# A change to a kernel

A Trainium2 kernel in raw Bass. Each change is traced through the code before it is run; then its result is given, and at the end why.

## The inputs

From the reference program:

~~~python
D_MODEL = 1024
BATCH = 1
SEQ = 1024
DEPTH = 1
DEC_BATCH = 8
DEC_SEQ = 1
PAST_LEN = 8192
PAGE_SIZE = 128
CONV_DIM = D_MODEL // 2
CONV_GROUPS = 8
CONV_WIDTH = 3
N_HEADS = 8
V_HEAD_DIM = (D_MODEL - CONV_DIM) // N_HEADS
QK_NOPE_DIM = 64
QK_ROPE_DIM = 32
Q_RANK = 384
KV_RANK = 256
MIX_DIM = CONV_DIM + N_HEADS * V_HEAD_DIM
IN_DIM = 3 * CONV_DIM + Q_RANK + KV_RANK + QK_ROPE_DIM
D_FF = -(-8 * D_MODEL // 768) * 256
ROPE_THETA = 10000.0
Q_BLOCK = 128
LN_EPS = 1e-5
RMS_EPS = 1e-6
ALPHA = (2 * DEPTH) ** 0.25
BETA = (8 * DEPTH) ** -0.25
SM_SCALE = (QK_NOPE_DIM + QK_ROPE_DIM) ** -0.5
NEG_INF = -1e30
kernel_name = 'hymba_conv_mla_deepnorm_adaln_step'
_drawn_inputs = setup_inputs
def setup_inputs(seed: int = 0) -> dict:
    key = jax.random.key(seed)
    ks = jax.random.split(key, 26)
    f32 = jnp.float32
    n_pages = PAST_LEN // PAGE_SIZE
    n_phys = (5 * DEC_BATCH * n_pages) // 4
    def nrm(k, shape, s):
        return jax.random.normal(k, shape, f32) * s
    page_table = jax.random.permutation(ks[5], n_phys)[:DEC_BATCH * n_pages].reshape(DEC_BATCH, n_pages).astype(jnp.int32)
    return {
        'x_prompt': nrm(ks[0], (BATCH, SEQ, D_MODEL), 1.0),
        'x_sample': nrm(ks[1], (DEC_BATCH, DEC_SEQ, D_MODEL), 1.0),
        'cache_latent': nrm(ks[2], (DEPTH, n_phys, PAGE_SIZE, KV_RANK), 1.0),
        'cache_k_rope': nrm(ks[3], (DEPTH, n_phys, PAGE_SIZE, QK_ROPE_DIM), 1.0),
        'state_conv': nrm(ks[4], (DEPTH, DEC_BATCH, CONV_WIDTH - 1, CONV_DIM), 1.0),
        'page_table': page_table,
        'c_prompt': nrm(ks[6], (BATCH, D_MODEL), 1.0),
        'c_sample': nrm(ks[7], (DEC_BATCH, D_MODEL), 1.0),
        'w_ada': nrm(ks[8], (DEPTH, D_MODEL, 6 * D_MODEL), 0.1 * D_MODEL ** -0.5),
        'b_ada': nrm(ks[9], (DEPTH, 6 * D_MODEL), 0.01),
        'w_in': nrm(ks[10], (DEPTH, D_MODEL, IN_DIM), D_MODEL ** -0.5),
        'conv_w': nrm(ks[11], (DEPTH, CONV_WIDTH, CONV_DIM), CONV_WIDTH ** -0.5),
        'g_q': 1.0 + nrm(ks[12], (DEPTH, Q_RANK), 0.02),
        'g_kv': 1.0 + nrm(ks[13], (DEPTH, KV_RANK), 0.02),
        'w_uq': nrm(ks[14], (DEPTH, Q_RANK, N_HEADS, QK_NOPE_DIM + QK_ROPE_DIM), Q_RANK ** -0.5),
        'w_uk': nrm(ks[15], (DEPTH, KV_RANK, N_HEADS, QK_NOPE_DIM), KV_RANK ** -0.5),
        'w_uv': nrm(ks[16], (DEPTH, KV_RANK, N_HEADS, V_HEAD_DIM), KV_RANK ** -0.5),
        'w_o': nrm(ks[17], (DEPTH, MIX_DIM, D_MODEL), BETA * MIX_DIM ** -0.5),
        'ln1_g': 1.0 + nrm(ks[18], (DEPTH, D_MODEL), 0.02),
        'ln1_b': nrm(ks[19], (DEPTH, D_MODEL), 0.01),
        'w_gate': nrm(ks[20], (DEPTH, D_MODEL, D_FF), D_MODEL ** -0.5),
        'w_up': nrm(ks[21], (DEPTH, D_MODEL, D_FF), D_MODEL ** -0.5),
        'w_down': nrm(ks[22], (DEPTH, D_FF, D_MODEL), BETA * D_FF ** -0.5),
        'ln2_g': 1.0 + nrm(ks[23], (DEPTH, D_MODEL), 0.02),
        'ln2_b': nrm(ks[24], (DEPTH, D_MODEL), 0.01),
    }
def setup_inputs(seed=0):
    import zlib
    import numpy as np
    out = dict(_drawn_inputs(seed))
    spreads = {}
    factors = {'cache_latent': 8.0,
     'cache_k_rope': 8.0,
     'g_q': 8.0,
     'g_kv': 2.703,
     'ln1_g': 2.79,
     'ln1_b': 5.432,
     'ln2_g': 2.904,
     'ln2_b': 5.696}
    for name, (base, spread) in spreads.items():
        noise = np.random.default_rng([zlib.crc32(name.encode()), seed]).standard_normal(out[name].shape)
        drawn = base * np.exp(spread * noise) if base else spread * noise
        out[name] = __import__('jax').numpy.asarray(drawn.astype(out[name].dtype))
    for name, factor in factors.items():
        out[name] = (out[name] * factor).astype(out[name].dtype)
    return out
~~~

## The kernel

This version passes the check below. Parts that the changes do not touch are left out, as marked.

~~~python
from contextlib import ExitStack
import concourse.bass as bass
from concourse import mybir
F32 = mybir.dt.float32
F32R = mybir.dt.float32r
I32 = mybir.dt.int32
U32 = mybir.dt.uint32
ALU = mybir.AluOpType
ACT = mybir.ActivationFunctionType
AX_X = mybir.AxisListType.X
P = 128
D = 1024
KD = D // P
SEQ = 1024
NS = 8
TT = SEQ + NS
CONV = 512
KC = CONV // P
H = 8
NOPE, ROPE, HD, VD = 64, 32, 96, 64
QR, KVR = 384, 256
# ... lines 22 to 24 left out
PAST = 8192
NPG = PAST // PAGE
NAT = QR + KVR + ROPE
# ... lines 28 to 33 left out
    def __init__(self, eng, sem, base=0):
        self.eng, self.sem, self.base, self.n = eng, sem, base, 0
# ... lines 36 to 46 left out
class Core:
    def __init__(self, nc, ctx):
        self.nc, self.ctx = nc, ctx
        self.stage_sems = []
        self.ps = ctx.enter_context(nc.psum_tensor("ps", [P, 8, 512], F32))
        self.ident = self.sb("ident", [P, P])
        self.modT = self.sb("modT", [P, 6 * KD, NS + 1])
        self.attn_sT = self.sb("attn_sT", [P, KC, NS])
    def sb(self, name, shape, dt=F32):
        return self.ctx.enter_context(self.nc.sbuf_tensor(name, shape, dt))
    def sem(self, name):
        self.stage_sems.append(self.nc.alloc_semaphore(name=name))
        return self.stage_sems[-1]
    def lasting_sem(self, name):
        return self.ctx.enter_context(self.nc.semaphore(name))
# ... lines 62 to 68 left out
TOK = 16
NGR = NS * PAST // (P * TOK)
GPS = NGR // NS
PARTS = 4
OW = KVR + 2
# ... lines 74 to 79 stand in the diff
    LOADS.append(("group", _g))
    if _g % 3 == 2 and FIRST + AHEAD + _g // 3 < FIRST + LATER:
        LOADS.append(("chunk", FIRST + AHEAD + _g // 3))
PLACE = {item: u for u, item in enumerate(LOADS)}
def phase_sample(core, io, S):
    nc = core.nc
    with ExitStack() as scope:
        def sb(name, shape, dt=F32):
            return scope.enter_context(nc.sbuf_tensor(name, shape, dt))
        sem = core.sem
        ps, ident, modT = core.ps, core.ident, core.modT
        ring = sb("ring", [P, RING, TOK * KVR])
        kraw = sb("kr_raw", [P, RING, TOK, ROPE])
        turned_rows = sb("rows_T", [P, 2 * TOK * (KVR + ROPE)])
        n0, n1, n2 = KD * NAT, KD * NAT + KQ * H * HD, KD * NAT + KQ * H * HD + KV * H * NOPE
        w_nat = turned_rows[:, 0:n0].rearrange("p (k n) -> p k n", n=NAT)
# ... lines 96 to 143 left out
        c_in, b_in, x_in, wn_in, wq_in, small_in = (sem(n) for n in (
# ... lines 145 to 147 left out
        lat_in = [sem(f"lat_in{j}") for j in range(RING)]
        kraw_in = [sem(f"kraw_in{j}") for j in range(RING)]
        row_out, ada_turned, padded, gather_set = sem("row_out"), sem("ada_turned"), sem("padded"), sem("gather_set")
        ada_sum, mod_out, ident_ok, idx_ok = sem("ada_sum"), sem("mod_out"), S["ident_ok"], sem("idx_ok")
        act1, pe1, dve1, out1 = sem("act1"), sem("pe1"), sem("dve1"), sem("out1")
        dve1_order, kn_read = sem("dve1_order"), sem("kn_read")
        turned, scored, s_out, summed, weighed, pT_clear = (sem(n) for n in (
            "rows_turned", "scored", "s_out", "s_summed", "weighed", "pT_clear"))
# ... lines 156 to 159 left out
        w_in_nat = io["w_in"][0].rearrange("(k p) n -> p k n", p=P)[:, :, 3 * CONV:]
# ... lines 161 to 168 left out
                                             "cqT", "latT", "q", "qT", "q_lat", "q_set"])}
        SLOTS = NGR + 6
# ... lines 171 to 177 stand in the diff
            return buffer("group", g).rearrange("p (i d) -> p i d", d=KVR)
        def wait_free(eng, kind, n):
            u = PLACE[kind, n]
            if u >= RING:
                used, m = LOADS[u - RING]
                eng.wait_ge(ada_sum if used == "chunk" else weighed, m + 1)
        def chunk_at(t):
            n = FIRST + AHEAD + (t - 5) // 3
# ... lines 186 to 191 stand in the diff
            return ps[:, PTURN if n == FIRST else MOD, 0:36]
        def mod_row(n):
            return 1 + n % 2 if n <= FIRST else MOD
        with nc.Block() as block:
            @block.sync
            def _(sp):
# ... lines 198 to 200 left out
                def store(s):
# ... lines 202 to 205 left out
                    stored_at = S["last_stored"] if s == NS - 1 else o_free[s % 2]
# ... lines 207 to 213 left out
                sp.dma_start(w_nat, w_in_nat).then_inc(wn_in, 16)
# ... lines 215 to 220 left out
                sp.dma_start(io["new_latent_sample"].rearrange("l b s r -> (l b s) r"), lat_s[:]).then_inc(out1, 16)
                sp.dma_start(io["new_k_rope_sample"].rearrange("l b s r -> (l b s) r"), kr_s[:]).then_inc(out1, 16)
                stored = 0
                for n in range(FIRST + AHEAD, FIRST + LATER):
                    while 3 * (n - FIRST - AHEAD) + 1 > GPS * stored + 9:
                        store(stored)
                        stored += 1
# ... lines 228 to 237 stand in the diff
                sp.wait_ge(o_free[1], 64 * (NS // 2))
            @block.gpsimd
            def _(pool):
                for g in range(PAGE // TOK):
                    pool.dma_start(S["pt"][g::PAGE // TOK, :].rearrange("q (s j) -> q s j", j=GPS),
                                   io["page_table"].rearrange("s (q j) -> q s j", j=GPS)).then_inc(S["pt_in"], 16)
                pool.iota(S["row"][:], [[0, 1]], base=0, channel_multiplier=1).then_inc(S["row_ok"], 1)
# ... lines 245 to 248 left out
                def join(s):
# ... lines 250 to 253 left out
                    for f in range(1, GPS):
                        part = o_all[:, s % 2, f]
                        pool.tensor_scalar(part, part, e4[:, s % 2, f:f + 1], None, ALU.mult).then_inc(merging, 1)
                        pool.wait_ge(merging, (2 * GPS - 2) * s + 2 * f)
                        last = pool.tensor_tensor(acc, acc, part, ALU.add)
# ... lines 259 to 263 left out
                for g in range(NGR):
                    wait_free(pool, "group", g)
                    if g >= RING:
                        pool.wait_ge(weighed, g - RING + 1)
                    ap = idx[:, g:g + 1].bitcast(U32)
                    pool.indirect_dma_start(buffer("group", g), None, lat_rows_d,
                                            bass.IndirectOffsetOnAxis(ap=ap, axis=0),
                                            bounds_check=n_rows - 1).then_inc(lat_in[g % RING], 16)
                    pool.indirect_dma_start(kraw[:, g % RING].rearrange("p i d -> p (i d)"), None, kr_rows_d,
                                            bass.IndirectOffsetOnAxis(ap=ap, axis=0),
                                            bounds_check=n_rows - 1).then_inc(kraw_in[g % RING], 16)
                    if g % GPS == 3 and g > 2 * GPS:
                        join(g // GPS - 2)
# ... lines 277 to 282 stand in the diff
                act.dma_start(cs[:], io["rope_sample"].partition_broadcast(NS)).then_inc(small_in, 16)
                act.wait_ge(c_in, 32)
                act.activation(csil, crow, ACT.Silu).then_inc(act1, 1)
                def row(n):
                    act.wait_ge(ada_sum, n + 1)
                    wait(act, ada_turned, n - 1)
                    act.activation(mod_part[:, n % 2], ps[:, mod_row(n), :], ACT.Copy).then_inc(row_out, 1)
# ... lines 290 to 292 left out
                act.activation(nat_part[:, 0:QR], ps[:, 3, 0:QR], ACT.Copy)
                act.activation(nat_part[:, QR:], ps[:, 4, 0:NAT - QR], ACT.Copy).then_inc(act1, 1)
# ... lines 295 to 301 left out
                for t in range(SLOTS):
                    g = t - 3
                    if 0 <= g < NGR:
                        act.wait_ge(weighed, g + 1)
                        act.activation(o_all[:, g // GPS % 2, g % GPS, 0:KVR], ps[:, PO, 0:KVR], ACT.Copy).then_inc(o_out, 1)
# ... lines 307 to 324 left out
                    for half in range(2):
                        g = t - 1
                        if 0 <= g < NGR:
                            act.wait_ge(scored, g + 1)
                            wait(act, summed, g)
                            act.activation(s_sb[:, 2 * half:2 * half + 2], ps[:, 2 * half:2 * half + 2, :], ACT.Copy).then_inc(s_out, 1)
                        g = t - 2
                        if half == 0 and 0 <= g < NGR:
                            act.wait_ge(p_turned, g + 1)
                            wait(act, weighed, g - 1)
                            if g == 0:
                                act.wait_ge(pT_clear, 1)
# ... lines 337 to 342 stand in the diff
                pe.wait_ge(act1, A["silu_c"])
                for k in range(KD):
# ... lines 345 to 347 left out
                pe.wait_ge(x_in, 16)
# ... lines 349 to 381 left out
                pe.wait_ge(wn_in, 16)
# ... lines 383 to 392 left out
                pe.matmul(ps[0:NS, 4, 0:NAT - QR], gather4[:, 0:NS], nat_part[:, QR:], start=True, stop=True).then_inc(pe1, 1)
# ... lines 394 to 471 left out
                def weigh(g):
# ... lines 473 to 478 left out
                    last.then_inc(weighed, 1)
# ... lines 480 to 495 left out
            def _(dve):
# ... lines 497 to 501 left out
                dve.wait_ge(S["pt_in"], 16 * (PAGE // TOK))
                dve.wait_ge(S["row_ok"], 1)
                order.mark(dve.tensor_scalar(S["row"][:], S["row"][:], PAGE // TOK - 1, None, ALU.bitwise_and))
                order.then(dve.tensor_scalar(S["idx"][:], S["pt"][:], PAGE // TOK, None, ALU.mult))
                dve.tensor_tensor(S["idx"][:], S["idx"][:], S["row"][:].to_broadcast([P, NGR]), ALU.add).then_inc(idx_ok, 1)
# ... lines 507 to 564 left out
                def turn_keys(g):
                    dve.wait_ge(kraw_in[g % RING], 16 * (g // RING + 1))
                    dve.transpose(krT[:, g % 2].rearrange("p i n -> p (i n)"),
                                  kraw[:, g % RING].rearrange("p i d -> p (i d)")).then_inc(turned, 1)
# ... lines 569 to 600 left out
                for t in range(SLOTS):
                    if 1 <= t < NGR:
                        dve.wait_ge(lat_in[t % RING], 16 * (t // RING + 1))
# ... lines 604 to 612 left out
                    if 1 <= t < NGR:
                        turn_rows(t, 2)
                    if 1 <= t < NGR:
# ... lines 616 to 629 left out
                        dve.wait_ge(mx_out, GPS * (s + 1))
                        dve.tensor_reduce(o_row[:, s % 2, KVR + 1:], m4[:, s % 2], AX_X, ALU.min).then_inc(top_out, 1)
# ... lines 632 to 637 stand in the diff
                dve.wait_ge(o_out, NGR)
                step.then(dve.tensor_scalar(final, parts[:, 0], e4[:, (NS - 1) % 2, 0:1], None, ALU.mult))
                for f in range(1, GPS):
                    last = dve.scalar_tensor_tensor(final, parts[:, f], e4[:, (NS - 1) % 2, f:f + 1], final, ALU.mult, ALU.add)
# ... lines 642 to 647 stand in the diff
        self.rows_in, self.top_out, self.e_out, self.normed, self.turned, self.oT_out, self.valued, self.done = (
            core.lasting_sem("join_" + n) for n in ("rows_in", "top", "e", "normed", "turned", "oT", "valued", "done"))
        self.order = core.lasting_sem("join_order")
# ... lines 651 to 705 left out
def phase_input(core, io, M):
    nc = core.nc
    ps, ident, modT, U, Mc = core.ps, core.ident, core.modT, M["U"], M["Mc"]
    sem = core.sem
    NT = SEQ // P
    HALF = KD // 2
    with ExitStack() as scope:
        def sb(name, shape, dt=F32):
            return scope.enter_context(nc.sbuf_tensor(name, shape, dt))
        def over(*tiles):
            with ExitStack() as inner:
                return [inner.enter_context(nc.sbuf_tensor(name, shape, dt)) for name, shape, dt in tiles]
        join = M["join"]
        (u32,) = over(("x_held", [P, 2 * D], F32), ("wn_held", [P, 2 * NAT], F32), ("u32", [P, 512], F32))[2:]
        (w_uv,) = over(("w_uv_s", [P, KV, H * VD], F32))
        whl_odd, raw = over(("wc_odd", [P, 2, KD, P], F32R), ("wc_raw", [P, 2, HALF, P], F32))
        ahead = M["ahead"]
        x_nat = ahead["x_nat"]
        hold_x = sb("input_x", [P, 2 * D + 2 * NAT + 512])
# ... lines 725 to 727 left out
        cn, gq, gkv, cs, sq = over(("cn", [P, 2, NAT], F32), ("gq", [P, QR], F32), ("gkv", [P, KVR], F32),
                                   ("cs", [P, NT, ROPE], F32), ("sq", [P, QR], F32))
        state, cw, x_s = over(("state", [2 * NS, CONV], F32), ("cw", [3, CONV], F32), ("x_s", [NS * KD, P], F32))
        hy, ci, o32 = sb("conv_hy", [P, TT]), sb("conv_in", [P, 2 + TT]), sb("conv_o", [P, 2, 384])
        whl_first = M["Mc_flat"][:, KD * NAT:KD * NAT + 2 * KD * P].rearrange("p (a k n) -> p a k n", a=2, k=KD)
        u_s = sb("u_s2", [P, KD, NS])
        stat = sb("stat", [P, 2, 6])
        kin = sb("kin", [P, ROPE])
# ... lines 736 to 744 stand in the diff
        turned, t_hi, t_lo, shifted, order_s, st_turned = (sem(n) for n in (
            "nb_turned", "nb_hi", "nb_lo", "nb_shifted", "nb_order", "nb_state"))
# ... lines 747 to 749 left out
        wc_hi, wc_lo, summed, read, gated, o_hi, o_lo, corder = (sem(n) for n in (
            "wc_hi", "wc_lo", "wc_summed", "wc_read", "wc_gated", "wc_ohi", "wc_olo", "wc_order"))
        w_nat, cqT, latT, krT = M["w_nat"], M["cqT"], M["latT"], M["krT"]
        stT, cwT, kept = M["stateT"], M["convT"], M["conv_kept"]
        M["first"] = first = FirstHeads(core, ahead)
        M["conv_read"], M["conv_done"] = (read, 2 * 3 * KC), (o_lo, 3 * KC)
        FIRST_AT = {2: 0, 3: 1, 4: 2, 5: 3, 7: 4}
        x_d = io["x_prompt"][0].rearrange("(t p) n -> t p n", p=P)
        w_d = io["w_in"][0].rearrange("(k p) n -> k p n", p=P)
        wc_d = io["w_in"][0].rearrange("(f k p) n -> f p k n", p=P, k=HALF)
        lat_d = io["new_latent_prompt"][0, 0].rearrange("(t p) r -> t p r", p=P)
        kr_d = io["new_k_rope_prompt"][0, 0].rearrange("(t p) r -> t p r", p=P)
        XB, TB = 6, 4
# ... lines 763 to 773 stand in the diff
            else:
                eng.wait_ge(x_in[t % 2], 16 * (t // 2))
# ... lines 776 to 783 left out
        with nc.Block() as block:
            @block.sync
            def _(sp):
                def load_x(t):
                    wait(sp, x_turned, 2 * (t - 1))
# ... lines 789 to 800 stand in the diff
                sp.dma_start(gq[:], io["g_q"][0].partition_broadcast(P)).then_inc(norm_in, 16)
                sp.dma_start(gkv[:], io["g_kv"][0].partition_broadcast(P)).then_inc(norm_in, 16)
# ... lines 803 to 807 left out
                for t in range(NT):
# ... lines 809 to 813 left out
                    if t == 5:
                        sp.wait_ge(x_turned, 2 * NT)
# ... lines 816 to 831 left out
            def _(pe):
                def turn_x(t):
                    wait_x(pe, t)
                    for h in range(2):
                        wait(pe, x_scaled, 2 * (t - 1) + h + 1)
# ... lines 837 to 839 left out
                        last.then_inc(x_turned, 1)
# ... lines 841 to 851 left out
                def project(t):
                    pe.wait_ge(u_lo, 2 * t + 2)
                    wait(pe, normed, t - 1)
# ... lines 855 to 862 stand in the diff
                                                 start=n == 0, stop=n == 3 * KD - 1)
                                n += 1
                    last.then_inc(projected, 1)
                def convolve(u):
# ... lines 867 to 875 left out
                    for k in range(KD):
                        for w, x in split_passes([whl(n)[:, hl, k] for hl in range(2)], [U[:, hl, k, t0:t0 + tn] for hl in range(2)]):
# ... lines 878 to 883 left out
                for c in range(KC):
# ... lines 885 to 894 left out
                pe.wait_ge(u_lo, 2 * NT)
# ... lines 896 to 906 left out
            def _(act):
# ... lines 908 to 916 stand in the diff
                    act.activation(latT[:, 0, :, token_cols(t)], ps[:, TB + 1, 0:KVR].rearrange("p (k n) -> p k n", n=P), ACT.Copy).then_inc(t_hi, 1)
                def split_hi(j):
# ... lines 919 to 921 left out
                        act.wait_ge(join.done, 2)
# ... lines 923 to 932 stand in the diff
                    b = 2 * (t % 2)
# ... lines 934 to 951 left out
                for n in range(NC):
# ... lines 953 to 960 left out
                    if n % 3 == 0:
                        for c, (t0, tn) in enumerate(CH):
# ... lines 963 to 965 left out
                            act.activation(hy[:, t0:t0 + tn], ps[:, u % 6, 0:tn], ACT.Copy).then_inc(read, 1)
                    if n % 3 == 2:
                        for c, (t0, tn) in enumerate(CH):
                            v = 3 * (n // 3) + c
                            act.wait_ge(gated, v + 1)
                            act.activation(Mc[:, 0, n // 3, t0:t0 + tn], o32[:, v % 2, 0:tn], ACT.Copy).then_inc(o_hi, 1)
            @block.gpsimd
            def _(pool):
                for n in range(2 * NT):
                    t, h = n // 2, n % 2
                    at = U[:, :, 4 * h:4 * h + 4, token_cols(t)]
                    pool.wait_ge(u_hi, n + 1)
                    pool.tensor_tensor(at[:, 1], u32[:].rearrange("p (k n) -> p k n", n=P), at[:, 0].bitcast(F32), ALU.subtract).then_inc(u_lo, 1)
# ... lines 979 to 981 left out
            def _(dve):
                order = Order(dve, order_s)
                usorder = Order(dve, us_order)
                def modulate(t, h):
# ... lines 986 to 989 left out
                    dve.wait_ge(x_turned, n + 1)
                    wait(dve, u_lo, n)
# ... lines 992 to 1000 stand in the diff
                    order.mark(dve.tensor_copy(krT[ROPE * 2:ROPE * 3, 0, tok], ps[0:ROPE, TB + 1, 256:384]))
                    order.mark(dve.tensor_tensor(cqT[:, 1, :, tok], ps[:, TB, 0:QR].rearrange("p (k n) -> p k n", n=P),
                                                 cqT[:, 0, :, tok].bitcast(F32), ALU.subtract))
                    order.then(dve.tensor_tensor(latT[:, 1, :, tok], ps[:, TB + 1, 0:KVR].rearrange("p (k n) -> p k n", n=P),
                                                 latT[:, 0, :, tok].bitcast(F32), ALU.subtract))
                    dve.tensor_tensor(krT[ROPE * 2:ROPE * 3, 1, tok], ps[0:ROPE, TB + 1, 256:384],
                                      krT[ROPE * 2:ROPE * 3, 0, tok].bitcast(F32), ALU.subtract).then_inc(t_lo, 1)
                def split_lo(j):
                    n, f = halves[j]
                    dve.wait_ge(wc_hi, j + 1)
# ... lines 1011 to 1020 stand in the diff
                order.mark(dve.tensor_copy(stT[:].rearrange("p c s j -> p (c s j)"), ps[:, TB, 0:64]))
# ... lines 1022 to 1027 left out
                usorder.mark(dve.tensor_tensor(U[:, 1, :, SEQ:], u_s[:], U[:, 0, :, SEQ:].bitcast(F32), ALU.subtract))
# ... lines 1029 to 1070 left out
                for n in range(NC):
# ... lines 1072 to 1091 left out
                    if n % 3 == 2:
                        for c, (t0, tn) in enumerate(CH):
# ... lines 1094 to 1100 left out
                            dve.tensor_tensor(Mc[:, 1, k, t0:t0 + tn], o32[:, v % 2, 0:tn],
                                              Mc[:, 0, k, t0:t0 + tn].bitcast(F32), ALU.subtract).then_inc(o_lo, 1)
                dve.wait_ge(o_lo, 3 * KC)
class FirstHeads:
# ... lines 1105 to 1128 left out
    def split_hi(self, act, j):
        if j < 3:
            act.wait_ge(self.qk_in, 16 * 7)
            act.activation(self.parts[j][0][:, 0], self.parts[j][1], ACT.Copy).then_inc(self.hi, 1)
        else:
            act.wait_ge(self.v_in[j - 3], 16)
            act.activation(self.uv[:, 0, j - 3], self.v_raw[:], ACT.Copy).then_inc(self.hi, 1)
    def split_lo(self, dve, j):
        dve.wait_ge(self.hi, j + 1)
        if j < 3:
            w, raw = self.parts[j]
            dve.tensor_tensor(w[:, 1], raw, w[:, 0].bitcast(F32), ALU.subtract).then_inc(self.lo, 1)
        else:
            dve.tensor_tensor(self.uv[:, 1, j - 3], self.v_raw[:], self.uv[:, 0, j - 3].bitcast(F32), ALU.subtract).then_inc(self.lo, 1)
# ... lines 1143 to 1148 left out
def phase_prompt_attention(core, io, M):
    nc = core.nc
    ps, ident = core.ps, core.ident
    sem = core.sem
    cqT, latT, krT, Ma = M["cqT"], M["latT"], M["krT"], M["Ma"]
    NT = SEQ // P
    input_sems = core.taken_sems()
    with ExitStack() as scope:
        def sb(name, shape, dt=F32):
            return scope.enter_context(nc.sbuf_tensor(name, shape, dt))
# ... lines 1159 to 1174 left out
        M["attention_done"] = (a_lo_last := sem("pa_a_lo"), NU // 4)
# ... lines 1176 to 1190 left out
        turned, pt_act, pt_dve, weighed = (sem("pa_" + n) for n in ("turned", "pt_act", "pt_dve", "weighed"))
# ... lines 1192 to 1234 left out
        with nc.Block() as block:
# ... lines 1236 to 1256 left out
            def _(pool):
                def rotary(item):
                    kind, g, c, bank = item
# ... lines 1260 to 1263 left out
                    pool.tensor_tensor(at[:, 1], r1[NOPE:HD], at[:, 0].bitcast(F32), ALU.subtract).then_inc(r_lo, 1)
                def out_lo(k):
# ... lines 1266 to 1269 left out
                    pool.tensor_tensor(at[:, 1], o32[:], at[:, 0].bitcast(F32), ALU.subtract).then_inc(a_lo, 1)
# ... lines 1271 to 1290 left out
            def _(act):
                def split_q(j):
# ... lines 1293 to 1295 left out
                    act.activation(uq2[:, j % 2, 0], uq_raw, ACT.Copy).then_inc(uq_hi, 1)
                def split_k(i):
# ... lines 1298 to 1300 left out
                    act.activation(uk2[:, 0], uk, ACT.Copy).then_inc(uk_hi, 1)
                def item_hi(item):
                    kind, i, c, bank = item
# ... lines 1304 to 1312 left out
                    if kind == "v":
                        act.activation(V[:, c, :], ps[:, bank, :], ACT.Copy).then_inc(v_out, 1)
                def rotary_hi(item):
                    kind, g, c, bank = item
                    act.wait_ge(r_sum, count(item))
                    act.activation(QT[NOPE:HD, g % 2, 0, c * 512:(c + 1) * 512], r1[NOPE:HD], ACT.Copy).then_inc(r_hi, 1)
# ... lines 1319 to 1325 left out
                def copy_turned(u):
                    for b in OF_UNIT[u]:
                        k0, n = BATCHES[b][1:]
                        if BY_ACT[b]:
                            act.wait_ge(turned, b + 1)
                            wait(act, weighed, u // 2 - 1)
# ... lines 1332 to 1377 left out
            def _(pe):
# ... lines 1379 to 1387 left out
                def project(item):
                    kind, i, c, bank = item
# ... lines 1390 to 1484 left out
            def _(dve):
# ... lines 1486 to 1492 left out
                def item_first(item):
                    kind, i, c, bank = item
# ... lines 1495 to 1503 left out
                def item_second(item):
                    kind, i, c, bank = item
# ... lines 1506 to 1511 left out
                def key_low(item, hh):
                    kind, i, c, bank = item
# ... lines 1514 to 1573 left out
        self.core, self.banks, self.x_rows = core, banks, x_rows
# ... lines 1575 to 1584 left out
        self.gb_in, self.x_in, self.turned = s("gb_in"), [s(f"x_in{j}") for j in range(nb)], s("turned")
# ... lines 1586 to 1682 left out
        self.w_in = [core.lasting_sem("head_in0"), core.lasting_sem("head_in1")]
# ... lines 1684 to 1709 left out
def phase_output_ffn(core, io, M):
    nc = core.nc
    ps, ident, modT = core.ps, core.ident, core.modT
    sem = core.sem
    X, Xh, head = M["X"], M["Xh"], M["head"]
# ... lines 1715 to 1717 left out
    with ExitStack() as outer:
        def f32(scope, name, shape, dt=F32):
            return scope.enter_context(nc.sbuf_tensor(name, shape, dt))
# ... lines 1721 to 1749 left out
        back, u_order, u_32, u_hi, u_lo = (sem("u2_" + n) for n in ("back", "order", "32", "hi", "lo"))
# ... lines 1751 to 1782 left out
        with nc.Block() as block:
# ... lines 1784 to 1850 left out
            def _(pe):
# ... lines 1852 to 1938 left out
                for p, (s, c) in enumerate(START):
                    if p == 0:
                        pe.wait_ge(gu_lo, 2)
                        pe.wait_ge(u_lo, 6)
                    elif p == 1:
                        pe.wait_ge(u_lo, 12)
# ... lines 1945 to 1948 left out
                    if p == 4:
                        pe.wait_ge(u_lo, 18)
# ... lines 1951 to 1990 left out
            def _(act):
                def split_hi(m):
                    act.wait_ge(w_in_s[m % 2], 16 * ((m - HEAD) // 2 + 1))
                    act.activation(wo[:, m, 0], wo_raw[:, m % 2], ACT.Copy).then_inc(w_hi, 1)
                def event(what, t):
# ... lines 1996 to 1998 left out
                    elif t < 8:
                        act.wait_ge(summed, 8 * (t // 3 + 1))
                        for h in range(2):
                            act.wait_ge(u_32, 2 * t + h + 1)
                            act.activation(Xh[h][:, 0, :, t * P:(t + 1) * P], four(t, h), ACT.Copy).then_inc(u_hi, 1)
                def split_gu(s, passes):
                    act.wait_ge(gu_in[s], 32 * passes)
                    for j in range(2):
                        act.activation(w[:, s, j, 0], raw[:, s, j], ACT.Copy).then_inc(gu_hi, 1)
                def split_d(s):
                    act.activation(wd[:, s, 0], raw_d[:, s], ACT.Copy).then_inc(d_hi, 1)
                def hidden(at, b, s, c, before, reused=None):
# ... lines 2011 to 2018 left out
                    act.activation(hid[:, s, 0, t0:t0 + tn], h32[:, b, 0:tn], ACT.Copy).then_inc(h_hi, 1)
# ... lines 2020 to 2107 left out
            def _(dve):
                order, order_u = Order(dve, us_order), Order(dve, u_order)
                def event(what, t):
# ... lines 2111 to 2113 left out
                    elif t < 8:
# ... lines 2115 to 2118 left out
                        for h in range(2):
                            dve.wait_ge(u_hi, 2 * t + h + 1)
                            dve.tensor_tensor(Xh[h][:, 1, :, t * P:(t + 1) * P], four(t, h),
                                              Xh[h][:, 0, :, t * P:(t + 1) * P].bitcast(F32), ALU.subtract).then_inc(u_lo, 1)
                    else:
                        for h in range(2):
                            dve.wait_ge(back, 2 * t + h + 1)
                            part = us[:, 4 * h:4 * h + 4]
# ... lines 2127 to 2130 left out
                            dve.tensor_tensor(Xh[h][:, 1, :, SEQ:], part, Xh[h][:, 0, :, SEQ:].bitcast(F32),
                                              ALU.subtract).then_inc(u_lo, 1)
                def split_lo(s, n):
                    for j in range(2):
                        dve.wait_ge(gu_hi, n * 2 + j + 1)
                        dve.tensor_tensor(w[:, s, j, 1], raw[:, s, j], w[:, s, j, 0].bitcast(F32), ALU.subtract).then_inc(gu_lo, 1)
                def split_d(s, n):
                    dve.wait_ge(d_hi, n + 1)
                    dve.tensor_tensor(wd[:, s, 1], raw_d[:, s], wd[:, s, 0].bitcast(F32), ALU.subtract).then_inc(d_lo, 1)
                def hidden(at, b, s, c, before):
# ... lines 2141 to 2147 left out
                    dve.tensor_tensor(hid[:, s, 1, t0:t0 + tn], h32[:, b, 0:tn],
                                      hid[:, s, 0, t0:t0 + tn].bitcast(F32), ALU.subtract).then_inc(h_lo, 1)
# ... lines 2150 to 2167 left out
                for m in range(HEAD, KD):
                    dve.wait_ge(w_hi, m - HEAD + 1)
                    dve.tensor_tensor(wo[:, m, 1], wo_raw[:, m % 2], wo[:, m, 0].bitcast(F32), ALU.subtract).then_inc(w_lo, 1)
# ... lines 2171 to 2196 left out
                dve.wait_ge(u_lo, 18)
# ... lines 2198 to 2236 left out
def build(nc, io):
    with ExitStack() as ctx:
        core = Core(nc, ctx)
# ... lines 2240 to 2246 stand in the diff
                below.enter_context(nc.sbuf_tensor(name + "_below", [P, cols], F32))
            ahead["x_nat"] = below.enter_context(nc.sbuf_tensor("x_nat", [P, 2, D], F32))
            ahead["wn_raw"] = below.enter_context(nc.sbuf_tensor("wn_raw", [P, 2, NAT], F32))
        decode_scope = ExitStack()
        with decode_scope:
            def sb(name, shape, dt=F32):
                return decode_scope.enter_context(nc.sbuf_tensor(name, shape, dt))
            S = dict(new_token, ahead=ahead, kr_s=sb("kr_s", [NS, ROPE]),
                     q32=sb("q_lat32", [P, NS, 8, 32]), zk=sb("q_rope32", [P, NS, 32]),
                     pt=sb("pt", [P, NGR], I32), row=sb("row", [P, 1], I32), idx=sb("idx", [P, NGR], I32),
                     pt_in=core.lasting_sem("pt_in"), row_ok=core.lasting_sem("row_ok"), ident_ok=core.lasting_sem("ident_ok"))
            phase_sample(core, io, S)
            core.end_stage()
        prompt(core, io, new_token, ahead)
def prompt(core, io, new_token, ahead):
# ... lines 2262 to 2281 stand in the diff
        def sb(name, shape, dt=F32):
            return scope.enter_context(nc.sbuf_tensor(name, shape, dt))
        M["head"] = OutputHead(core)
        M["cqT"], M["latT"] = sb("cqT_hl", [P, 2, KQ, SEQ], F32R), sb("latT_hl", [P, 2, KV, SEQ], F32R)
        with ExitStack() as inner:
            M["U"] = inner.enter_context(nc.sbuf_tensor("U", [P, 2, KD, TT], F32R))
            M["stateT"] = inner.enter_context(nc.sbuf_tensor("stateT", [P, KC, NS, 2], F32))
            M["convT"] = inner.enter_context(nc.sbuf_tensor("convT", [P, KC, 3], F32))
            with ExitStack() as join_scope:
                M["join"] = DecodeJoin(core, join_scope, new_token)
                phase_input(core, io, M)
        phase_prompt_attention(core, io, M)
    phase_output_ffn(core, io, M)
# ... lines 2295 to 2299 left out
_INS = ['x_prompt', 'x_sample', 'cache_latent', 'cache_k_rope', 'state_conv', 'page_table', 'c_prompt', 'c_sample',
        'w_ada', 'b_ada', 'w_in', 'conv_w', 'g_q', 'g_kv', 'w_uq', 'w_uk', 'w_uv', 'w_o', 'ln1_g', 'ln1_b',
        'w_gate', 'w_up', 'w_down', 'ln2_g', 'ln2_b']
_OUTS = [('y_prompt', (1, SEQ, D)), ('y_sample', (NS, 1, D)), ('new_latent_prompt', (1, 1, SEQ, KVR)),
         ('new_k_rope_prompt', (1, 1, SEQ, ROPE)), ('new_conv_prompt', (1, 1, 2, CONV)),
# ... lines 2305 to 2316 left out
    arrays, io = {}, {}
    for name, a in given.items():
        arrays[f"in_{name}"] = a
        io[name] = nc.dram_tensor(f"in_{name}", a.shape, mybir.dt.from_np(a.dtype), kind="ExternalInput").ap()
    for name, shape in _OUTS:
        io[name] = nc.dram_tensor(f"out_{name}", shape, F32, kind="ExternalOutput").ap()
# ... lines 2323 to 2325 left out
~~~

## The check

Each version is built for the chip and then run in the instruction-level simulator with its race detector on. The run must end, and the outputs must be finite and agree with the reference within bounds. A version can fail by a data race, a semaphore race, a deadlock, NaN or inf, wrong values, a read of memory that it has not written, or a refusal by the build. The simulator fills memory that was never written with NaN and refuses most reads of bytes that still belong to an earlier tile. The race detector takes semaphore waits and drains, with what follows from them, as order. Queue order serves between TensorE's matmuls and transposes, except in the row-tile case below; on another engine it does not order a compute instruction's write after an earlier compute instruction's read, whatever the distance. It also counts as data races, when nothing orders them, two engines on one PSUM bank and 32-partition quadrant, reads included; two matmuls from different row tiles of one tiling mode into one bank and quadrant; and two Pool instructions in which different Q7 cores both read or both write the same 16 partitions, the cores being counted from each operand's start partition. A wait on an engine's compute instruction covers its earlier compute instructions. Most reads of SBUF or PSUM bytes last written under another tensor's name are refused, padding included.

## Change 1, to the kernel above

~~~diff
--- before.py
+++ after.py
@@ -74,6 +74,7 @@
 RING = 6
 FIRST, LATER = 4, 8
 AHEAD = 1
+LAST_SLOTS = 4
 CHUNK_SEMS = 8
 LOADS = [("chunk", n) for n in range(FIRST + AHEAD)]
 for _g in range(NGR):
@@ -171,7 +172,7 @@
         def row_of(s):
             return o_row[:, s % 2]
         def buffer(kind, n):
-            return ring[:, PLACE[kind, n] % RING]
+            return ring[:, (PLACE[kind, n] + LAST_SLOTS) % RING]
         def chunk(n):
             return buffer("chunk", n).rearrange("p (k c) -> p k c", c=512)
         def rows_of(g):
@@ -186,6 +187,11 @@
             return n if t >= 5 and t % 3 == 2 and n < FIRST + LATER else None
         def wait_chunk(eng, n):
             eng.wait_ge(ada_in[n % CHUNK_SEMS], 16 * (n // CHUNK_SEMS + 1))
+        ahead = S["ahead"]
+        def ahead_raw(k):
+            if k < 2:
+                return ahead["wn_raw"][:, k]
+            return ahead["wn_in_Mc"][:, k - 2] if k < 6 else ahead["wn_in_Ma"][:, k - 6]
         def sums_of(n):
             if n < FIRST:
                 return ps[:, 0, 0:36]
@@ -228,10 +234,12 @@
                     load_chunk(n)
                 for s in range(stored, NS - 1):
                     store(s)
-                ahead = S["ahead"]
                 for t in range(2):
                     sp.dma_start(ahead["x_nat"][:, t], io["x_prompt"][0, t * P:(t + 1) * P, :]).then_inc(ahead["x_in"][t], 16)
                     sp.dma_start(ahead["wn_raw"][:, t], io["w_in"][0, t * P:(t + 1) * P, 3 * CONV:]).then_inc(ahead["wn_in"][t], 16)
+                for k in range(2, KD):
+                    sp.wait_ge(weighed, NGR - 4 if k < 6 else NGR - 2)
+                    sp.dma_start(ahead_raw(k), io["w_in"][0, k * P:(k + 1) * P, 3 * CONV:]).then_inc(ahead["wn_in"][2 if k < 6 else 3], 16)
                 store(NS - 1)
                 sp.wait_ge(out1, 32)
                 sp.wait_ge(o_free[0], 64 * (NS // 2 + 1))
@@ -277,6 +285,9 @@
                 join(NS - 2)
             @block.scalar
             def _(act):
+                def ahead_hi(k):
+                    act.wait_ge(ahead["wn_in"][k if k < 2 else 2 if k < 6 else 3], 16 if k < 2 else 64 if k < 6 else 32)
+                    act.activation(ahead["w_nat"][0][:, k], ahead_raw(k), ACT.Copy).then_inc(ahead["wn_hi"], 1)
                 act.dma_start(xs[:], io["x_sample"].rearrange("b s d -> (b s) d")).then_inc(x_in, 16)
                 act.dma_start(g_q[:], io["g_q"][0].partition_broadcast(NS)).then_inc(small_in, 16)
                 act.dma_start(g_kv[:], io["g_kv"][0].partition_broadcast(NS)).then_inc(small_in, 16)
@@ -337,6 +348,13 @@
                             act.activation(pT[:, g % 2, :, :, 0:H],
                                            ps[:, PTURN, :].rearrange("p (i c h) -> p i c h", i=4, c=4)[:, :, :, 0:H],
                                            ACT.Copy).then_inc(pT_out, 1)
+                    if t == NGR + 1:
+                        act.wait_ge(out1, 32)
+                        act.wait_ge(weighed, NGR - 3)
+                        for k in range(KD // 2):
+                            ahead_hi(k)
+                for k in range(KD // 2, KD):
+                    ahead_hi(k)
             @block.tensor
             def _(pe):
                 pe.wait_ge(ident_ok, 2)
@@ -632,6 +650,12 @@
                 dve.wait_ge(mod_out, FIRST + LATER)
                 order.mark(dve.tensor_scalar(modT[:, 2 * KD:3 * KD], modT[:, 2 * KD:3 * KD], 1.0, None, ALU.add))
                 order.then(dve.tensor_scalar(modT[:, 4 * KD:], modT[:, 4 * KD:], 1.0, None, ALU.add))
+                def ahead_lo(k):
+                    dve.wait_ge(ahead["wn_hi"], k + 1)
+                    dve.tensor_tensor(ahead["w_nat"][1][:, k], ahead_raw(k), ahead["w_nat"][0][:, k].bitcast(F32), ALU.subtract)\
+                       .then_inc(ahead["wn_lo"], 1)
+                for k in range(KD // 2):
+                    ahead_lo(k)
                 final, parts = row_of(NS - 1)[:, 0:KVR + 1], o_all[:, (NS - 1) % 2]
                 step = Order(dve, last_order)
                 dve.wait_ge(e_out, NS)
@@ -642,6 +666,9 @@
                     if f < GPS - 1:
                         step.then(last)
                 last.then_inc(merged_last, 1)
+                for k in range(KD // 2, KD):
+                    ahead_lo(k)
+                dve.wait_ge(ahead["wn_lo"], KD)
 class DecodeJoin:
     def __init__(self, core, scope, S):
         self.core, self.lat_s, self.s_new, self.last_stored = core, S["lat_s"], S["s_new"], S["last_stored"]
@@ -736,9 +763,7 @@
         t1 = sb("rt1", [P, 2, 16])
         t2 = sb("rt2", [P, 2, 16])
         x_in, small_in, norm_in = [sem("pi_x_in0"), sem("pi_x_in1")], sem("pi_small_in"), sem("pi_norm_in")
-        wn_in = ahead["wn_in"] + [sem(f"pi_wn_in{k}") for k in range(2, KD)]
-        x_turned, x_scaled, x_32, u_hi, u_lo, wn_hi, wn_lo = (sem("pi_" + n) for n in (
-            "x_turned", "x_scaled", "x_32", "u_hi", "u_lo", "wn_hi", "wn_lo"))
+        x_turned, x_scaled, x_32, u_hi, u_lo = (sem("pi_" + n) for n in ("x_turned", "x_scaled", "x_32", "u_hi", "u_lo"))
         us_turned, us_order = sem("pi_us_turned"), sem("pi_us_order")
         projected, sq1, squared, mean, root, normed = (sem(n) for n in (
             "nb_projected", "nb_sq1", "nb_squared", "nb_mean", "nb_root", "nb_normed"))
@@ -763,11 +788,6 @@
         NC = 3 * KC
         cols = [(n // 3) * P + CONV * (0, 2, 1)[n % 3] for n in range(NC)]
         halves = [(n, f) for n in range(NC) for f in range(2)]
-        def wn_raw(k):
-            if k < 2:
-                return ahead["wn_raw"][:, k]
-            part, at = (M["wn_in_Mc"], k - 2) if k < 6 else (M["wn_in_Ma"], k - 6)
-            return part[:, at]
         def wait_x(eng, t):
             if t < 2:
                 eng.wait_ge(ahead["x_in"][t], 16)
@@ -789,12 +809,8 @@
                     sp.dma_start(x_nat[:, t % 2], x_d[t]).then_inc(x_in[t % 2], 16)
                 def load_conv(j):
                     n, f = halves[j]
-                    if j == 0:
-                        sp.wait_ge(wn_lo, KD)
                     wait(sp, wc_lo, j - 1)
                     sp.dma_start(raw[:, f], wc_d[f][:, :, cols[n]:cols[n] + P]).then_inc(wc_in[f], 16)
-                for k in range(2, KD):
-                    sp.dma_start(wn_raw(k), w_d[k][:, 3 * CONV:]).then_inc(wn_in[k], 16)
                 sp.dma_start(x_s[:], io["x_sample"].rearrange("b s (k d) -> (b s k) d", d=P)).then_inc(small_in, 16)
                 sp.dma_start(state[:], io["state_conv"].rearrange("l s j n -> (l s j) n")).then_inc(small_in, 16)
                 sp.dma_start(cw[:], io["conv_w"][0]).then_inc(small_in, 16)
@@ -855,8 +871,6 @@
                     for b, at in ((0, slice(0, QR)), (1, slice(QR, NAT))):
                         n = 0
                         for k in range(KD):
-                            if t == 0 and b == 0:
-                                pe.wait_ge(wn_lo, k + 1)
                             left = [U[:, hl, k, t * P:(t + 1) * P] for hl in range(2)]
                             for x, w in split_passes(left, [w_nat[hl][:, k, at] for hl in range(2)]):
                                 last = pe.matmul(ps[:, 2 * (t % 2) + b, 0:at.stop - at.start], x, w,
@@ -908,9 +922,6 @@
                 def high_x(t, h):
                     act.wait_ge(x_32, 2 * t + h + 1)
                     act.activation(U[:, 0, 4 * h:4 * h + 4, token_cols(t)], u32[:].rearrange("p (k n) -> p k n", n=P), ACT.Copy).then_inc(u_hi, 1)
-                def high_w(k):
-                    act.wait_ge(wn_in[k], 16)
-                    act.activation(w_nat[0][:, k], wn_raw(k), ACT.Copy).then_inc(wn_hi, 1)
                 def hi(t):
                     act.wait_ge(turned, t + 1)
                     act.activation(cqT[:, 0, :, token_cols(t)], ps[:, TB, 0:QR].rearrange("p (k n) -> p k n", n=P), ACT.Copy)
@@ -923,10 +934,7 @@
                     wait(act, summed, 3 * (n - 1))
                     act.activation(whl(n)[:, 0, f * HALF:(f + 1) * HALF], raw[:, f], ACT.Copy).then_inc(wc_hi, 1)
                 high_x(0, 0)
-                high_w(0)
                 high_x(0, 1)
-                for k in range(1, KD):
-                    high_w(k)
                 high_x(1, 0)
                 high_x(1, 1)
                 for t in range(NT):
@@ -992,9 +1000,6 @@
                     dve.tensor_tensor(at, x, scale, ALU.mult).then_inc(x_scaled, 1)
                     dve.wait_ge(x_scaled, n + 1)
                     dve.tensor_tensor(at, at, shift, ALU.add).then_inc(x_32, 1)
-                def low_w(k):
-                    dve.wait_ge(wn_hi, k + 1)
-                    dve.tensor_tensor(w_nat[1][:, k], wn_raw(k), w_nat[0][:, k].bitcast(F32), ALU.subtract).then_inc(wn_lo, 1)
                 def lo(t):
                     dve.wait_ge(t_hi, t + 1)
                     tok = token_cols(t)
@@ -1011,10 +1016,7 @@
                     at = whl(n)[:, :, f * HALF:(f + 1) * HALF]
                     dve.tensor_tensor(at[:, 1], raw[:, f], at[:, 0].bitcast(F32), ALU.subtract).then_inc(wc_lo, 1)
                 modulate(0, 0)
-                low_w(0)
                 modulate(0, 1)
-                for k in range(1, KD):
-                    low_w(k)
                 modulate(1, 0)
                 modulate(1, 1)
                 dve.wait_ge(st_turned, 1)
@@ -2240,7 +2242,14 @@
         io["o_scratch"] = nc.dram_tensor("o_scratch", [NS, PARTS, H, OW], F32, kind="Internal").ap()
         new_token = dict(lat_s=core.sb("lat_s", [NS, KVR]), s_new=core.sb("s_new", [NS, H]),
                          last_stored=core.lasting_sem("last_stored"))
-        ahead = dict(x_in=[core.lasting_sem(f"ahead_x{t}") for t in range(2)], wn_in=[core.lasting_sem(f"ahead_w{t}") for t in range(2)])
+        ahead = dict(x_in=[core.lasting_sem(f"ahead_x{t}") for t in range(2)], wn_in=[core.lasting_sem(f"ahead_w{t}") for t in range(4)],
+                     wn_hi=core.lasting_sem("ahead_wn_hi"), wn_lo=core.lasting_sem("ahead_wn_lo"))
+        with ExitStack() as behind:
+            wide = behind.enter_context(nc.sbuf_tensor("w_nat_hi", [P, KD, NAT], F32R))
+            ahead["wn_in_Mc"] = behind.enter_context(nc.sbuf_tensor("wn_in_Mc", [P, 4, NAT], F32))
+            behind.enter_context(nc.sbuf_tensor("Mc_last", [P, 2 * KC * TT - (KD + 4) * NAT], F32))
+            ahead["w_nat"] = [wide, behind.enter_context(nc.sbuf_tensor("w_nat_lo", [P, KD, NAT], F32R))]
+            ahead["wn_in_Ma"] = behind.enter_context(nc.sbuf_tensor("wn_in_Ma", [P, 2, NAT], F32))
         with ExitStack() as below:
             for name, cols in (("mix", 2 * 2 * KC * TT), ("kept", KC * (2 + NS)), ("cq_lat", 2 * (KQ + KV) * SEQ),
                                ("u", 2 * KD * TT), ("state_conv_T", KC * NS * 2 + KC * 3)):
@@ -2262,20 +2271,18 @@
     nc = core.nc
     io["x1_scratch"] = nc.dram_tensor("x1_scratch", [TT, D], F32, kind="Internal").ap()
     with ExitStack() as behind:
-        behind.enter_context(nc.sbuf_tensor("Mc_first", [P, KD * NAT], F32))
-        wn_in_Mc = behind.enter_context(nc.sbuf_tensor("wn_in_Mc", [P, 4, NAT], F32))
-        behind.enter_context(nc.sbuf_tensor("Mc_last", [P, 2 * KC * TT - (KD + 4) * NAT], F32))
+        behind.enter_context(nc.sbuf_tensor("Mc_all", [P, 2 * KC * TT], F32))
         ahead["qkv_w"] = behind.enter_context(nc.sbuf_tensor("qkv_w", [P, 4 * D], F32R))
         ahead["qk_raw"] = behind.enter_context(nc.sbuf_tensor("qk_raw", [P, D], F32))
         ahead["mask"] = behind.enter_context(nc.sbuf_tensor("mask", [P, P], F32))
         behind.enter_context(nc.sbuf_tensor("Ma_middle", [P, KD * NAT - 5 * D - P], F32))
-        wn_in_Ma = behind.enter_context(nc.sbuf_tensor("wn_in_Ma", [P, 2, NAT], F32))
+        behind.enter_context(nc.sbuf_tensor("krT_first", [P, 2 * NAT], F32))
         behind.enter_context(nc.sbuf_tensor("krT_end", [P, 2 * SEQ - 2 * NAT], F32))
         ahead["v_raw"] = behind.enter_context(nc.sbuf_tensor("v_raw", [P, H * VD], F32))
     Mc, Ma = core.sb("mix_conv", [P, 2, KC, TT], F32R), core.sb("mix_attn", [P, 2, KC, TT], F32R)
     c_flat, a_flat = (m[:].rearrange("p a k t -> p (a k t)") for m in (Mc, Ma))
-    M = dict(ahead=ahead, wn_in_Mc=wn_in_Mc, wn_in_Ma=wn_in_Ma, Mc=Mc, Ma=Ma, Xh=(Mc, Ma), X=lambda hl, k: (Mc, Ma)[k // KC][:, hl, k % KC, :],
-             Mc_flat=c_flat, w_nat=[f[:, 0:KD * NAT].rearrange("p (k n) -> p k n", n=NAT) for f in (c_flat, a_flat)],
+    M = dict(ahead=ahead, Mc=Mc, Ma=Ma, Xh=(Mc, Ma), X=lambda hl, k: (Mc, Ma)[k // KC][:, hl, k % KC, :],
+             Mc_flat=c_flat, w_nat=ahead["w_nat"],
              krT=a_flat[:, KD * NAT:KD * NAT + 2 * SEQ].rearrange("p (a t) -> p a t", a=2),
              conv_kept=core.sb("conv_kept", [P, KC, 2 + NS]))
     with ExitStack() as scope:
~~~

### Trace

Step 1. Hunks in order.
- `LAST_SLOTS = 4` is new, and `buffer` rotates the ring slot by 4.
- `ahead_raw(k)` selects `wn_raw`, `wn_in_Mc` or `wn_in_Ma`.
- SP adds six DMAs after waits on `weighed`, using sems `wn_in[2]` and `wn_in[3]`.
- ACT adds `ahead_hi(0..3)` at t == 33 and `ahead_hi(4..7)` after the loop.
- DVE adds `ahead_lo(0..3)` before the final merge, `ahead_lo(4..7)` after it, and a wait for `wn_lo` at 8.
- phase_input loses its loads, splits and waits for these weights.
- build allocates `w_nat_hi`, `wn_in_Mc`, `Mc_last`, `w_nat_lo`, `wn_in_Ma`.
- prompt keeps placeholders and takes `w_nat` from `ahead`.

Step 2. Addresses, in words from the base after `new_token`. NAT = 672, so `w_nat_hi` is 0..5376 and `wn_in_Mc` is 5376..8064. `Mc_last` has 8256 - 8064 = 192 words, `w_nat_lo` is 8256..13632 and `wn_in_Ma` is 13632..14976. In the decode scope from the same base: `kr_s` 32, `q32` 2048, `zk` 256, `pt` 32, `row` 1 (8 if padded), `idx` 32, about 2408 in all. `ring` is the first tensor of phase_sample, with slots of 4096 words: slot 0 2408..6504, slot 1 ..10600, slot 2 ..14696, slot 3 ..18792. The new buffers therefore touch the small decode tensors and slots 0 to 3.

Step 3. Which groups end in those slots? LOADS has 5 chunks, 32 groups and 7 chunks after g = 2, 5, ..., 20, 44 entries in total. Group 31 is place 43, and (43 + 4) % 6 = 5. Group 30 lands in slot 4, 29 in 3, 28 in 2, 27 in 1, 26 in 0. No later load reaches slots 0 to 3. Places u and u - 6 still share a slot, so `wait_free` keeps its meaning: place 0 goes to slot 4, place 6 again to slot 4. The lines that would show a fixed slot number elsewhere are left out.

Step 4. Do the SP DMAs overwrite live rows? For k = 2..5 the wait is `weighed` at 28, so groups 0..27 are weighed, and the destination 5376..8064 lies in slots 0 and 1, groups 26 and 27. For k = 6, 7 the wait is 30, and 13632..14976 lies in slot 2 and the first 280 words of slot 3, groups 28 and 29. Both counts fit exactly. Turned rows of a group must exist before its score, and the score precedes its weighing, so the transposers' reads are also behind `weighed`.

Step 5. Does `ahead_hi` overwrite something read later? At t = 33 ACT has passed `act.wait_ge(weighed, g + 1)` with g = 30, so 31, and `p_turned` at 32 with g = 31. Group 31 has then been scored, so both its gathers landed and `idx` has no reader left; DVE waits `kraw_in` in `turn_keys`. `q32` and `zk` serve scores, the last of which is done. `kr_s` is the source of the store counted on `out1`, and `act.wait_ge(out1, 32)` needs both DMAs. Slot 0 needs 27 weighed, which holds. k = 4..7 writes 2688..5376, still slot 0.

Step 6. Does `ahead_lo` hit a live slot? It writes 8256..13632, slots 1 and 2, groups 27 and 28. DVE waits `wn_hi` at k + 1, and the first of those increments follows ACT's wait on 31 weighed. Its inputs are ordered too: ACT waited for the raw DMA before incrementing `wn_hi`.

Step 7. DMA counts. `wn_in[2]` gets four DMAs, 64, and each k in 2..5 waits for 64. `wn_in[3]` gets two, and the wait is 32. `wn_in[0]` and `[1]` get one each, wait 16. Only full totals are waited for.

Step 8. Is there a cycle? ACT at t = 33 waits for SP's loads, which come after `store(6)`. That store needs pool's `join(6)`, which needs ACT's e4 of sample 6 and o_out at 28. o_out 28 is issued at t = 30. The line that computes e4 is left out (307 to 324). The printed clues are `SLOTS = NGR + 6`, last t = 37, and SP's `GPS * stored + 9`, which gives 37 for sample 7 and 33 for sample 6. Work at slot 33 in those lines precedes the block within the iteration. This is the one dependence that stays unseen, and the clues favour e4(6) being issued in time.

Step 9. Remaining cross waits. SP's `weighed` at 30 needs PE, DVE, ACT up to t = 31 and pool, none behind SP's queue. The pT of group 31 is copied at t = 33 before the new block, so PE can reach 32. DVE's `ahead_lo(0..3)` needs `wn_hi` 4, which ACT gives at t = 33. DVE then waits `e_out` at 8, given by ACT in its last slots from a `top_out` in DVE's loop, already behind it. `store(7)` follows `merged_last`, which needs those and `o_out` at NGR, which ACT also gives in its loop. `ahead_hi(4..7)` waits for SP DMAs issued ahead of `store(7)`. No cycle in the printed lines.

Step 10. The removed waits in phase_input. PE's per-k `wn_lo` wait guarded `w_nat`. Now DVE ends the earlier block with `dve.wait_ge(ahead["wn_lo"], KD)`, and every `wn_lo` follows its `wn_hi`, so both halves are complete when that block ends. `load_conv(0)` waited because `wc_raw` (1024 words after 2·D) lies on `wn_raw`; its readers are all in the finished block. krT's writes over `wn_in_Ma` and `whl_first` over `wn_in_Mc` (5376..7424) likewise follow the last raw reads.

Step 11. Names. PE reads `w_nat[hl][:, k, at]` through the `w_nat_hi` and `w_nat_lo` handles, the names under which ACT and DVE wrote. Mc and Ma are allocated over them, but writes under `mix_conv` replace them at the same bytes as formerly, and `qkv_w` starts at 8256 as before. `krT_first` of 2·NAT replaces `wn_in_Ma` in prompt, so `v_raw` keeps its place. Is any byte between sample and projection rewritten? `x_nat` and `wn_raw` lie about 43,000 words up, and `conv_kept` starts at 16512, past 14976.

Step 12. Operands. ACT Copy from F32 SBUF to F32R SBUF and DVE subtract with a bitcast are the removed forms moved; all start at partition 0, so no quadrant mismatch arises. Lasting semaphores grow by four and the input stage loses eight; the complete number live is not printed.

Step 13. Weighing. The riskiest new access is the DMA into `wn_in_Ma` over slots 2 and 3, closed by `sp.wait_ge(weighed, NGR - 4 if k < 6 else NGR - 2)` with the rotation by 4. The remaining doubt is the hidden slot of e4 for sample 6 and any fixed ring slot in left-out lines. The forecast is that the version passes.

Verdict before the run: it passes the check (chance of passing: 82 in 100).

### Result

The version passed the check.

## Why change 1 passed

A near version read memory that it had not written, or went out of bounds:

~~~text
RuntimeError: Attempt to read data for sbuf tensor mix_conv (id: 74) accessed memory that's potentially conflicting with
  - w_nat_hi (line 2248, 
~~~

From that version to this one:

~~~diff
--- before.py
+++ after.py
@@ -2283,5 +2283,5 @@
     c_flat, a_flat = (m[:].rearrange("p a k t -> p (a k t)") for m in (Mc, Ma))
     M = dict(ahead=ahead, Mc=Mc, Ma=Ma, Xh=(Mc, Ma), X=lambda hl, k: (Mc, Ma)[k // KC][:, hl, k % KC, :],
-             Mc_flat=c_flat, w_nat=[f[:, 0:KD * NAT].rearrange("p (k n) -> p k n", n=NAT) for f in (c_flat, a_flat)],
+             Mc_flat=c_flat, w_nat=ahead["w_nat"],
              krT=a_flat[:, KD * NAT:KD * NAT + 2 * SEQ].rearrange("p (a t) -> p a t", a=2),
              conv_kept=core.sb("conv_kept", [P, KC, 2 + NS]))
~~~

The change moves the high/low split of the `w_in` columns into the sample stage. ACT and DVE now write the halves as `w_nat_hi` and `w_nat_lo`, before `mix_conv` and `mix_attn` exist over the same bytes. The easiest place to break it is the handle PE multiplies from. The deciding rule is stated in the check: most reads of bytes last written under another tensor's name are refused.

In the near version `M["w_nat"]` was built from `c_flat` and `a_flat`, views of `mix_conv` and `mix_attn`. Its message names exactly that pair: a read for `mix_conv` against `w_nat_hi`. `w_nat=ahead["w_nat"]` makes the read use the writer's name. In the kernel before the change the same view was sound, because `high_w` and `low_w` wrote through it.

The addresses agree either way: `w_nat_hi` covers words 0..5376 and `w_nat_lo` starts at 8256, the length of `mix_conv`. The near version's refusal is therefore likely one of naming only; a chip run is not run.

The early writes are also ordered. With `LAST_SLOTS = 4`, groups 26 to 29 end in ring slots 0 to 3. The waits on `weighed` at 28 and 30 precede the loads over them, and ACT has waited for 31 before its first copy.

The trace in hindsight. The forecast was right. Step 11 decided it: PE reads through the handles ACT and DVE wrote. Steps 3 to 6 recount correctly: 44 loads, group 31 in slot 5, and `weighed` at 28, 30 and 31. Step 8 rested on left-out lines: the slot in which ACT computes e4 for sample 6 was inferred from `GPS * stored + 9`. The pass settles that doubt, since no deadlock came, and also the doubts about a fixed ring slot elsewhere and the semaphore total. Step 13 named the DMA into `wn_in_Ma` as the riskiest access; the near version broke at the naming that step 11 closed.

To carry over. When a producer moves to an earlier stage and writes under a new tensor, check that every consumer reads through that tensor and not through a later one laid over the same bytes. Then recount which ring slots those bytes cover and the wait that frees each.
